# A change to a kernel

A Trainium2 kernel in Tile. Each change is traced through the code before it is run; then its result is given, and at the end why.

## The inputs

From the reference program:

~~~python
D_MODEL = 2048
BATCH = 1
SEQ = 512
DEPTH = 1
N_MIXERS = 2
GRID_W = 64
NA_HEADS = 16
NA_HEAD_DIM = D_MODEL // NA_HEADS
WIN_H = 8
WIN_W = 16
ML_PROJ_FACTOR = 2
ML_INNER = ML_PROJ_FACTOR * D_MODEL
ML_HEADS = 4
ML_HEAD_DIM = ML_INNER // ML_HEADS
ML_QKV_BLOCK = 4
ML_CONV_K = 4
ML_CHUNK = 64
MLP_HIDDEN = 4 * D_MODEL
RMS_EPS = 1e-6
LN_EPS = 1e-5
kernel_name = 'hybrid_natten_mlstm_encoder'
_drawn_inputs = setup_inputs
def setup_inputs(seed: int = 0) -> dict:
    key = jax.random.key(seed)
    ks = iter(jax.random.split(key, 32))
    nrm = lambda shape, s: jax.random.normal(next(ks), shape, jnp.float32) * s
    n_a = (DEPTH + N_MIXERS - 1) // N_MIXERS
    n_m = DEPTH // N_MIXERS
    D, I, NH = D_MODEL, ML_INNER, ML_HEADS
    f_bias = jnp.tile(jnp.linspace(3.0, 6.0, NH, dtype=jnp.float32), 2)
    return {
        'x': nrm((BATCH, SEQ, D), 1.0),
        'norm_mix': 1.0 + nrm((DEPTH, D), 0.02),
        'norm_mlp': 1.0 + nrm((DEPTH, D), 0.02),
        'na_w_qkv': nrm((n_a, D, 3 * D), D ** -0.5),
        'na_q_gain': 1.0 + nrm((n_a, NA_HEAD_DIM), 0.02),
        'na_k_gain': 1.0 + nrm((n_a, NA_HEAD_DIM), 0.02),
        'na_rel_bias': nrm((n_a, NA_HEADS, 2 * WIN_H - 1, 2 * WIN_W - 1), 0.1),
        'na_w_o': nrm((n_a, D, D), D ** -0.5),
        'ml_w_up': nrm((n_m, D, 2 * I), D ** -0.5),
        'ml_conv_w': nrm((n_m, ML_CONV_K, I), ML_CONV_K ** -0.5),
        'ml_conv_b': nrm((n_m, I), 0.02),
        'ml_w_q': nrm((n_m, I // ML_QKV_BLOCK, ML_QKV_BLOCK, ML_QKV_BLOCK), ML_QKV_BLOCK ** -0.5),
        'ml_w_k': nrm((n_m, I // ML_QKV_BLOCK, ML_QKV_BLOCK, ML_QKV_BLOCK), ML_QKV_BLOCK ** -0.5),
        'ml_w_v': nrm((n_m, I // ML_QKV_BLOCK, ML_QKV_BLOCK, ML_QKV_BLOCK), ML_QKV_BLOCK ** -0.5),
        'ml_w_ig': nrm((n_m, 3 * I, 2 * NH), (3 * I) ** -0.5),
        'ml_b_ig': nrm((n_m, 2 * NH), 0.1),
        'ml_w_fg': nrm((n_m, 3 * I, 2 * NH), (3 * I) ** -0.5),
        'ml_b_fg': f_bias[None, :] + nrm((n_m, 2 * NH), 0.1),
        'ml_out_norm': 1.0 + nrm((n_m, I), 0.02),
        'ml_skip': 1.0 + nrm((n_m, I), 0.02),
        'ml_w_down': nrm((n_m, I, D), I ** -0.5),
        'mlp_w1': nrm((DEPTH, D, MLP_HIDDEN), D ** -0.5),
        'mlp_w2': nrm((DEPTH, MLP_HIDDEN, D), MLP_HIDDEN ** -0.5),
    }
def setup_inputs(seed=0):
    import zlib
    import numpy as np
    out = dict(_drawn_inputs(seed))
    spreads = {}
    factors = {'norm_mix': 8.0,
     'norm_mlp': 8.889,
     'na_q_gain': 8.0,
     'na_k_gain': 8.0,
     'na_rel_bias': 3.809}
    for name, (base, spread) in spreads.items():
        noise = np.random.default_rng([zlib.crc32(name.encode()), seed]).standard_normal(out[name].shape)
        drawn = base * np.exp(spread * noise) if base else spread * noise
        out[name] = __import__('jax').numpy.asarray(drawn.astype(out[name].dtype))
    for name, factor in factors.items():
        out[name] = (out[name] * factor).astype(out[name].dtype)
    return out
~~~

## The kernel

This version passes the check below.

~~~python
from contextlib import ExitStack
import numpy as np
import concourse.bass as bass
import concourse.tile as tile
from concourse import mybir
from concourse.masks import make_identity
from concourse._compat import with_exitstack
F32 = mybir.dt.float32
F32R = mybir.dt.float32r
AF = mybir.ActivationFunctionType
ALU = mybir.AluOpType
AX = mybir.AxisListType
P = 128
T = 512
D = 2048
KT = D // P
ROWS, COLS = 8, 64
HEADS = 16
WIN_W = 16
HID = 8192
NCH = HID // D
QB = 4
CPB = COLS // QB
KW = 256
KSTART = (0, 64, 192, 256)
BOFF = (16, 8, 8, 0)
VOFF = (0, 128, 64, 192, 320, 256, 384)
VTILE = ((0, 1), (2, 3), (3, 4), (5, 6))
BW = 48 * ROWS
EPS = 1e-6
SCALE = float(P) ** -0.5
NEG = -3.0e38
def window_masks():
    m = np.full((QB, P, KW), NEG, np.float32)
    for b in range(QB):
        for cl in range(CPB):
            c = b * CPB + cl
            c0 = min(max(c - WIN_W // 2, 0), COLS - WIN_W)
            k0 = c0 - KSTART[b] // ROWS
            m[b, cl * ROWS:(cl + 1) * ROWS, k0 * ROWS:(k0 + WIN_W) * ROWS] = 0.0
    return m
@with_exitstack
def natten_mlp_kernel(ctx, tc, x, norm_mix, norm_mlp, w_qkv, q_gain, k_gain, bias, masks, w_o, w1, w2, out):
    nc = tc.nc
    const = ctx.enter_context(tc.tile_pool(name="const", bufs=1))
    act = ctx.enter_context(tc.tile_pool(name="act", bufs=16))
    res = ctx.enter_context(tc.tile_pool(name="res", bufs=16))
    work = ctx.enter_context(tc.tile_pool(name="work", bufs=32))
    raw = ctx.enter_context(tc.tile_pool(name="raw", bufs=2))
    hl = ctx.enter_context(tc.tile_pool(name="hl", bufs=4))
    small = ctx.enter_context(tc.tile_pool(name="small", bufs=4))
    pmm = ctx.enter_context(tc.tile_pool(name="pmm", bufs=3, space=bass.MemoryType.PSUM))
    pat = ctx.enter_context(tc.tile_pool(name="pat", bufs=5, space=bass.MemoryType.PSUM))
    def wtile(name, dt=F32):
        return work.tile([P, T], dt, tag="w", name=name)
    def bank(name):
        return pat.tile([P, T], F32, tag="b", name=name)
    ident = const.tile([P, P], F32, name="ident")
    make_identity(nc, ident)
    ones = const.tile([P, P], F32, name="ones")
    nc.vector.memset(ones, 1.0 / P)
    ones_r = const.tile([P, P], F32R, name="ones_r")
    nc.vector.tensor_copy(out=ones_r, in_=ones)
    onesd = const.tile([P, P], F32, name="onesd")
    nc.vector.memset(onesd, 1.0 / D)
    onesd_r = const.tile([P, P], F32R, name="onesd_r")
    nc.vector.tensor_copy(out=onesd_r, in_=onesd)
    eps = const.tile([P, 1], F32, name="eps")
    nc.vector.memset(eps, EPS)
    g_mix = const.tile([P, KT], F32, name="g_mix")
    g_mlp = const.tile([P, KT], F32, name="g_mlp")
    g_q = const.tile([P, 1], F32, name="g_q")
    g_k = const.tile([P, 1], F32, name="g_k")
    for dst, src in ((g_mix, norm_mix), (g_mlp, norm_mlp), (g_q, q_gain), (g_k, k_gain)):
        nc.gpsimd.dma_start(out=dst, in_=src.rearrange("(k p) -> p k", p=P))
    x_v = x.rearrange("(r j c) d -> j c r d", r=ROWS, j=QB)
    out_v = out.rearrange("(r j c) d -> j c r d", r=ROWS, j=QB)
    def load_x(n):
        t = raw.tile([P, QB, T], F32, tag="raw", name=f"x_{n}")
        for j in range(QB):
            nc.scalar.dma_start(out=t[:, j, :], in_=x_v[j, :, :, n * T:(n + 1) * T])
        return t
    def transposed(src, cols, name):
        ps = bank(name)
        for j in range(QB):
            nc.tensor.transpose(out=ps[:, j * P:(j + 1) * P], in_=src[:, j, cols], identity=ident)
        return ps
    def split(src, name):
        h = wtile(f"{name}h", F32R)
        l = wtile(f"{name}l", F32R)
        nc.scalar.activation(h, src, AF.Copy)
        nc.vector.tensor_tensor(out=l, in0=src, in1=h.bitcast(F32), op=ALU.subtract)
        return h, l
    def load_w(src, name):
        t = raw.tile([P, KT, P], F32, tag="raw", name=f"w_{name}")
        nc.sync.dma_start(out=t, in_=src.rearrange("(k p) n -> p k n", p=P))
        parts = []
        for i in range(4):
            h = hl.tile([P, 4, P], F32R, tag="wh", name=f"wh_{name}_{i}")
            l = hl.tile([P, 4, P], F32R, tag="wl", name=f"wl_{name}_{i}")
            s = t[:, 4 * i:4 * i + 4, :]
            nc.scalar.activation(h, s, AF.Copy)
            nc.vector.tensor_tensor(out=l, in0=s, in1=h.bitcast(F32), op=ALU.subtract)
            parts.append((h, l))
        return parts
    def product(src, a, name):
        w = load_w(src, name)
        ps = pmm.tile([P, T], F32, tag="mm", name=f"mm_{name}")
        for k in range(KT):
            h, l = w[k // 4]
            ah, al = a[k]
            nc.tensor.matmul(out=ps, lhsT=h[:, k % 4, :], rhs=ah, start=(k == 0), stop=False)
            nc.tensor.matmul(out=ps, lhsT=h[:, k % 4, :], rhs=al, start=False, stop=False)
            nc.tensor.matmul(out=ps, lhsT=l[:, k % 4, :], rhs=ah, start=False, stop=(k == KT - 1))
        return ps
    def rsqrt_mean(sq, ones_t, name, pool_out=None):
        sh, sl = split(sq, f"sq_{name}")
        ms = bank(f"ms_{name}")
        nc.tensor.matmul(out=ms, lhsT=ones_t, rhs=sh, start=True, stop=False)
        nc.tensor.matmul(out=ms, lhsT=ones_t, rhs=sl, start=False, stop=True)
        ln = wtile(f"ln_{name}")
        nc.scalar.activation(ln, ms, AF.Ln, bias=eps)
        y = wtile(f"y_{name}")
        nc.scalar.activation(y, ln, AF.Exp, scale=-0.5)
        u = wtile(f"u_{name}")
        nc.vector.scalar_tensor_tensor(out=u, in0=y, scalar=-0.5, in1=y, op0=ALU.mult, op1=ALU.mult)
        v = wtile(f"v_{name}")
        nc.vector.scalar_tensor_tensor(out=v, in0=ms, scalar=eps, in1=u, op0=ALU.add, op1=ALU.mult)
        r = pool_out if pool_out is not None else wtile(f"r_{name}")
        nc.vector.scalar_tensor_tensor(out=r, in0=v, scalar=1.5, in1=y, op0=ALU.add, op1=ALU.mult)
        return r
    xa = []
    sqa = const.tile([P, T], F32, name="sqa")
    for n in range(4):
        t = load_x(n)
        for m in range(4):
            k = 4 * n + m
            ps = transposed(t, slice(m * P, (m + 1) * P), f"xt_{k}")
            h = act.tile([P, T], F32R, tag="h", name=f"xh_{k}")
            l = act.tile([P, T], F32R, tag="l", name=f"xl_{k}")
            nc.scalar.activation(h, ps, AF.Copy, scale=g_mix[:, k:k + 1])
            nc.vector.scalar_tensor_tensor(out=l, in0=ps, scalar=g_mix[:, k:k + 1], in1=h.bitcast(F32),
                                           op0=ALU.mult, op1=ALU.subtract)
            if k == 0:
                nc.scalar.activation(sqa, ps, AF.Square)
            else:
                sq = wtile(f"xsq_{k}")
                nc.scalar.activation(sq, ps, AF.Square)
                nc.gpsimd.tensor_tensor(out=sqa, in0=sqa, in1=sq, op=ALU.add)
            xa.append((h, l))
    rstd = const.tile([P, T], F32, name="rstd")
    rsqrt_mean(sqa, onesd_r, "x", rstd)
    mask = [wtile(f"mask_{i}") for i in range(2)]
    for i in range(2):
        nc.gpsimd.dma_start(out=mask[i].rearrange("p (b k) -> p b k", b=2),
                            in_=masks[2 * i:2 * i + 2].rearrange("b p k -> p b k"))
    def qk_head(h, off, gain, name):
        ps = product(w_qkv[:, off + h * P:off + (h + 1) * P], xa, f"{name}{h}")
        q = wtile(f"{name}_{h}")
        nc.vector.tensor_tensor(out=q, in0=ps, in1=rstd, op=ALU.mult)
        sq = wtile(f"{name}s_{h}")
        nc.scalar.activation(sq, q, AF.Square)
        r = rsqrt_mean(sq, ones_r, f"{name}{h}")
        qn = wtile(f"{name}n_{h}")
        nc.vector.scalar_tensor_tensor(out=qn, in0=q, scalar=gain, in1=r, op0=ALU.mult, op1=ALU.mult)
        return split(qn, f"{name}n_{h}")
    def v_head(h):
        ps = product(w_qkv[:, 2 * D + h * P:2 * D + (h + 1) * P], xa, f"v{h}")
        vt = wtile(f"vt_{h}")
        nc.vector.tensor_tensor(out=vt, in0=ps, in1=rstd, op=ALU.mult)
        parts = []
        for g in range(2):
            offs = VOFF[4 * g:4 * g + 4]
            n = len(offs) * P
            pv = bank(f"pv_{h}_{g}")
            for i, o in enumerate(offs):
                nc.tensor.transpose(out=pv[:, i * P:(i + 1) * P], in_=vt[:, o:o + P], identity=ident)
            vh = wtile(f"vh_{h}_{g}", F32R)
            vl = wtile(f"vl_{h}_{g}", F32R)
            nc.scalar.activation(vh[:, :n], pv[:, :n], AF.Copy)
            nc.vector.tensor_tensor(out=vl[:, :n], in0=pv[:, :n], in1=vh[:, :n].bitcast(F32), op=ALU.subtract)
            parts.append((vh, vl))
        return parts
    def attend(h, q, k, v):
        bt = wtile(f"bt_{h}")
        nc.gpsimd.dma_start(out=bt[:, :BW], in_=bias[h])
        o = bank(f"o_{h}")
        for pr in range(2):
            bm = wtile(f"bm_{h}_{pr}")
            for i in range(2):
                b = 2 * pr + i
                nc.vector.tensor_tensor(out=bm[:, i * KW:(i + 1) * KW], in0=mask[pr][:, i * KW:(i + 1) * KW],
                                        in1=bt[:, BOFF[b] * ROWS:BOFF[b] * ROWS + KW], op=ALU.add)
            s = bank(f"s_{h}_{pr}")
            for i in range(2):
                b = 2 * pr + i
                qs, ks, os = slice(b * P, (b + 1) * P), slice(KSTART[b], KSTART[b] + KW), slice(i * KW, (i + 1) * KW)
                nc.tensor.matmul(out=s[:, os], lhsT=q[0][:, qs], rhs=k[0][:, ks], start=True, stop=False)
                nc.tensor.matmul(out=s[:, os], lhsT=q[0][:, qs], rhs=k[1][:, ks], start=False, stop=False)
                nc.tensor.matmul(out=s[:, os], lhsT=q[1][:, qs], rhs=k[0][:, ks], start=False, stop=True)
            t = wtile(f"t_{h}_{pr}")
            nc.vector.scalar_tensor_tensor(out=t, in0=s, scalar=SCALE, in1=bm, op0=ALU.mult, op1=ALU.add)
            nm = small.tile([P, 2], F32, tag="nm", name=f"nm_{h}_{pr}")
            nc.vector.tensor_reduce(out=nm, in_=t.rearrange("p (b k) -> p b k", b=2), axis=AX.X, op=ALU.max, negate=True)
            sm = small.tile([P, 2], F32, tag="sm", name=f"sm_{h}_{pr}")
            e = wtile(f"e_{h}_{pr}")
            for i in range(2):
                nc.scalar.activation(e[:, i * KW:(i + 1) * KW], t[:, i * KW:(i + 1) * KW], AF.Exp,
                                     bias=nm[:, i:i + 1], accum_out=sm[:, i:i + 1])
            rs = small.tile([P, 2], F32, tag="rs", name=f"rs_{h}_{pr}")
            nc.vector.reciprocal(out=rs, in_=sm)
            p = wtile(f"p_{h}_{pr}")
            for i in range(2):
                nc.vector.tensor_scalar(out=p[:, i * KW:(i + 1) * KW], in0=e[:, i * KW:(i + 1) * KW],
                                        scalar1=rs[:, i:i + 1], scalar2=None, op0=ALU.mult)
            pt = bank(f"pt_{h}_{pr}")
            for i in range(4):
                nc.tensor.transpose(out=pt[:, i * P:(i + 1) * P], in_=p[:, i * P:(i + 1) * P], identity=ident)
            ph = wtile(f"ph_{h}_{pr}", F32R)
            pl = wtile(f"pl_{h}_{pr}", F32R)
            nc.scalar.activation(ph, pt, AF.Copy)
            nc.vector.tensor_tensor(out=pl, in0=pt, in1=ph.bitcast(F32), op=ALU.subtract)
            for i in range(2):
                b = 2 * pr + i
                qs = slice(b * P, (b + 1) * P)
                for n in range(2):
                    vi = VTILE[b][n]
                    vh, vl = (z[:, (vi % 4) * P:(vi % 4 + 1) * P] for z in v[vi // 4])
                    ks = slice((2 * i + n) * P, (2 * i + n + 1) * P)
                    nc.tensor.matmul(out=o[:, qs], lhsT=vh, rhs=ph[:, ks], start=(n == 0), stop=False)
                    nc.tensor.matmul(out=o[:, qs], lhsT=vh, rhs=pl[:, ks], start=False, stop=False)
                    nc.tensor.matmul(out=o[:, qs], lhsT=vl, rhs=ph[:, ks], start=False, stop=(n == 1))
        r = res.tile([P, T], F32, tag="r", name=f"at_{h}")
        nc.scalar.activation(r, o, AF.Copy)
        return r
    heads = []
    for h in range(HEADS):
        q = qk_head(h, 0, g_q, "q")
        k = qk_head(h, D, g_k, "k")
        v = v_head(h)
        heads.append(attend(h, q, k, v))
    oa = [split(heads[h], f"oa_{h}") for h in range(HEADS)]
    xb = []
    acc = []
    for f in range(KT):
        if f % 4 == 0:
            xr = load_x(f // 4)
        ps = product(w_o[:, f * P:(f + 1) * P], oa, f"o{f}")
        px = transposed(xr, slice((f % 4) * P, (f % 4 + 1) * P), f"xr_{f}")
        xt = small.tile([P, T], F32, tag="xt", name=f"xr_{f}", bufs=1)
        nc.scalar.activation(xt, px, AF.Copy)
        a = res.tile([P, T], F32, tag="r", name=f"acc_{f}")
        nc.vector.tensor_tensor(out=a, in0=ps, in1=xt, op=ALU.add)
        if f == 0:
            nc.scalar.activation(sqa, a, AF.Square)
        else:
            sq = small.tile([P, T], F32, tag="xt", name=f"asq_{f}", bufs=1)
            nc.scalar.activation(sq, a, AF.Square)
            nc.gpsimd.tensor_tensor(out=sqa, in0=sqa, in1=sq, op=ALU.add)
        h = act.tile([P, T], F32R, tag="h", name=f"ah_{f}")
        l = act.tile([P, T], F32R, tag="l", name=f"al_{f}")
        nc.scalar.activation(h, a, AF.Copy, scale=g_mlp[:, f:f + 1])
        nc.vector.scalar_tensor_tensor(out=l, in0=a, scalar=g_mlp[:, f:f + 1], in1=h.bitcast(F32),
                                       op0=ALU.mult, op1=ALU.subtract)
        xb.append((h, l))
        acc.append(a)
    rstd2 = const.tile([P, T], F32, name="rstd2")
    for c in range(NCH):
        ha = []
        for n in range(KT):
            col = (c * KT + n) * P
            ps = product(w1[:, col:col + P], xb, f"h{c}_{n}")
            if c == 0 and n == 0:
                rsqrt_mean(sqa, onesd_r, "a", rstd2)
            z = small.tile([P, T], F32, tag="z", name=f"z_{c}_{n}", bufs=2)
            nc.vector.scalar_tensor_tensor(out=z, in0=ps, scalar=0.0, in1=rstd2, op0=ALU.max, op1=ALU.mult)
            nc.scalar.activation(z, z, AF.Square)
            ha.append(split(z, f"ha_{c}_{n}"))
        for f in range(KT):
            ps = product(w2[c * D:(c + 1) * D, f * P:(f + 1) * P], ha, f"y{c}_{f}")
            nc.vector.tensor_tensor(out=acc[f], in0=acc[f], in1=ps, op=ALU.add)
            if c == NCH - 1:
                py = bank(f"py_{f}")
                for j in range(QB):
                    nc.tensor.transpose(out=py[:, j * P:(j + 1) * P], in_=acc[f][:, j * P:(j + 1) * P], identity=ident)
                y = small.tile([P, QB, P], F32, tag="z", name=f"yo_{f}", bufs=2)
                nc.scalar.activation(y.rearrange("p j d -> p (j d)"), py, AF.Copy)
                for j in range(QB):
                    nc.scalar.dma_start(out=out_v[j, :, :, f * P:(f + 1) * P], in_=y[:, j, :])
def kernel(**inputs):
    import concourse.bacc as bacc
    from concourse.bass_utils import run_bass_kernel_spmd
    a = {k: np.asarray(v) for k, v in inputs.items()}
    rb = a["na_rel_bias"][0]
    wide = np.zeros((HEADS, rb.shape[1], 63), np.float32)
    wide[:, :, 16:47] = rb
    cl = np.arange(CPB)[:, None, None, None]
    r = np.arange(ROWS)[None, :, None, None]
    u = np.arange(48)[None, None, :, None]
    i = np.arange(ROWS)[None, None, None, :]
    bias = wide[:, i - r + 7 + 0 * u + 0 * cl, u - cl + 15 + 0 * r + 0 * i].reshape(HEADS, P, BW)
    ins = {
        "x": a["x"].reshape(T, D),
        "norm_mix": a["norm_mix"].reshape(D),
        "norm_mlp": a["norm_mlp"].reshape(D),
        "w_qkv": a["na_w_qkv"][0],
        "q_gain": a["na_q_gain"].reshape(P),
        "k_gain": a["na_k_gain"].reshape(P),
        "bias": bias,
        "masks": window_masks(),
        "w_o": a["na_w_o"][0],
        "w1": a["mlp_w1"][0],
        "w2": a["mlp_w2"][0],
    }
    nc = bacc.Bacc("TRN2", target_bir_lowering=False, num_devices=1)
    arrays, args = {}, []
    for name, v in ins.items():
        v = np.ascontiguousarray(v)
        arrays[f"in_{name}"] = v
        args.append(nc.dram_tensor(f"in_{name}", v.shape, mybir.dt.from_np(v.dtype), kind="ExternalInput").ap())
    out = nc.dram_tensor("out_0", (T, D), F32, kind="ExternalOutput").ap()
    with tile.TileContext(nc) as tc:
        natten_mlp_kernel(tc, *args, out)
    res = run_bass_kernel_spmd(nc, [arrays], core_ids=[0])
    return res.results[0]["out_0"].reshape(a["x"].shape)
~~~

## The check

Each version is built for the chip and then run in the instruction-level simulator with its race detector on. The run must end, and the outputs must be finite and agree with the reference within bounds. A version can fail by a data race, a semaphore race, a deadlock, NaN or inf, wrong values, a read of memory that it has not written, or a refusal by the build. The simulator fills memory that was never written with NaN and refuses most reads of bytes that still belong to an earlier tile. Tile gives a tile its slot at its first write; tiles of one tag take their slots in the order in which the code first writes them, while other ready work may be reordered; a deadlock over slots is found when the kernel is built.

## Change 1, to the kernel above

~~~diff
--- before.py
+++ after.py
@@ -21,32 +21,33 @@
 NCH = HID // D
 QB = 4
 CPB = COLS // QB
-KW = 256
-KSTART = (0, 64, 192, 256)
-BOFF = (16, 8, 8, 0)
-VOFF = (0, 128, 64, 192, 320, 256, 384)
-VTILE = ((0, 1), (2, 3), (3, 4), (5, 6))
+NPC = 4
+KTP = KT // NPC
 BW = 48 * ROWS
 EPS = 1e-6
 SCALE = float(P) ** -0.5
 NEG = -3.0e38
 def window_masks():
-    m = np.full((QB, P, KW), NEG, np.float32)
-    for b in range(QB):
+    def mask(block, first, width):
+        m = np.full((P, width * ROWS), NEG, np.float32)
         for cl in range(CPB):
-            c = b * CPB + cl
-            c0 = min(max(c - WIN_W // 2, 0), COLS - WIN_W)
-            k0 = c0 - KSTART[b] // ROWS
-            m[b, cl * ROWS:(cl + 1) * ROWS, k0 * ROWS:(k0 + WIN_W) * ROWS] = 0.0
-    return m
+            c0 = min(max(block * CPB + cl - WIN_W // 2, 0), COLS - WIN_W) - first
+            m[cl * ROWS:(cl + 1) * ROWS, c0 * ROWS:(c0 + WIN_W) * ROWS] = 0.0
+        return m
+    return np.concatenate([mask(0, 0, 32), mask(3, 32, 32)], axis=1), mask(1, 0, 48)
+class Unit:
+    def __init__(self, name, src, act, done, early=False):
+        self.name, self.src, self.act, self.done, self.early = name, src, act, done, early
+        self.raw, self.parts, self.ps, self.piece = {}, {}, None, None
 @with_exitstack
-def natten_mlp_kernel(ctx, tc, x, norm_mix, norm_mlp, w_qkv, q_gain, k_gain, bias, masks, w_o, w1, w2, out):
+def natten_mlp_kernel(ctx, tc, x, norm_mix, norm_mlp, w_qkv, q_gain, k_gain, bias, mask_ends, mask_inner,
+                      w_o, w1, w2, out):
     nc = tc.nc
     const = ctx.enter_context(tc.tile_pool(name="const", bufs=1))
-    act = ctx.enter_context(tc.tile_pool(name="act", bufs=16))
-    res = ctx.enter_context(tc.tile_pool(name="res", bufs=16))
+    act = ctx.enter_context(tc.tile_pool(name="act", bufs=KT))
+    res = ctx.enter_context(tc.tile_pool(name="res", bufs=KT))
     work = ctx.enter_context(tc.tile_pool(name="work", bufs=32))
-    raw = ctx.enter_context(tc.tile_pool(name="raw", bufs=2))
+    raw = ctx.enter_context(tc.tile_pool(name="raw", bufs=5))
     hl = ctx.enter_context(tc.tile_pool(name="hl", bufs=4))
     small = ctx.enter_context(tc.tile_pool(name="small", bufs=4))
     pmm = ctx.enter_context(tc.tile_pool(name="pmm", bufs=3, space=bass.MemoryType.PSUM))
@@ -55,238 +56,330 @@
         return work.tile([P, T], dt, tag="w", name=name)
     def bank(name):
         return pat.tile([P, T], F32, tag="b", name=name)
+    def ttile(name):
+        return small.tile([P, T], F32, tag="t", name=name, bufs=1)
+    nc.scalar.preload_act_table_set("natural_log_exp_and_others")
     ident = const.tile([P, P], F32, name="ident")
     make_identity(nc, ident)
-    ones = const.tile([P, P], F32, name="ones")
-    nc.vector.memset(ones, 1.0 / P)
-    ones_r = const.tile([P, P], F32R, name="ones_r")
-    nc.vector.tensor_copy(out=ones_r, in_=ones)
-    onesd = const.tile([P, P], F32, name="onesd")
-    nc.vector.memset(onesd, 1.0 / D)
-    onesd_r = const.tile([P, P], F32R, name="onesd_r")
-    nc.vector.tensor_copy(out=onesd_r, in_=onesd)
+    ones_r = {}
+    for n in (P, D):
+        tmp = ttile(f"ones_{n}")
+        nc.vector.memset(tmp[:, :P], 1.0 / n)
+        ones_r[n] = const.tile([P, P], F32R, name=f"ones_r_{n}")
+        nc.vector.tensor_copy(out=ones_r[n], in_=tmp[:, :P])
     eps = const.tile([P, 1], F32, name="eps")
     nc.vector.memset(eps, EPS)
     g_mix = const.tile([P, KT], F32, name="g_mix")
     g_mlp = const.tile([P, KT], F32, name="g_mlp")
     g_q = const.tile([P, 1], F32, name="g_q")
     g_k = const.tile([P, 1], F32, name="g_k")
-    for dst, src in ((g_mix, norm_mix), (g_mlp, norm_mlp), (g_q, q_gain), (g_k, k_gain)):
+    for dst, src in ((g_mix, norm_mix), (g_q, q_gain), (g_k, k_gain), (g_mlp, norm_mlp)):
         nc.gpsimd.dma_start(out=dst, in_=src.rearrange("(k p) -> p k", p=P))
     x_v = x.rearrange("(r j c) d -> j c r d", r=ROWS, j=QB)
     out_v = out.rearrange("(r j c) d -> j c r d", r=ROWS, j=QB)
-    def load_x(n):
-        t = raw.tile([P, QB, T], F32, tag="raw", name=f"x_{n}")
-        for j in range(QB):
-            nc.scalar.dma_start(out=t[:, j, :], in_=x_v[j, :, :, n * T:(n + 1) * T])
-        return t
-    def transposed(src, cols, name):
+    def transposed(srcs, name):
         ps = bank(name)
-        for j in range(QB):
-            nc.tensor.transpose(out=ps[:, j * P:(j + 1) * P], in_=src[:, j, cols], identity=ident)
+        for j, s in enumerate(srcs):
+            nc.tensor.transpose(out=ps[:, j * P:(j + 1) * P], in_=s, identity=ident)
         return ps
-    def split(src, name):
-        h = wtile(f"{name}h", F32R)
-        l = wtile(f"{name}l", F32R)
+    def pair(in_act, name):
+        if in_act:
+            return (act.tile([P, T], F32R, tag="h", name=f"{name}h"), act.tile([P, T], F32R, tag="l", name=f"{name}l"))
+        return wtile(f"{name}h", F32R), wtile(f"{name}l", F32R)
+    def split(src, name, in_act=False):
+        h, l = pair(in_act, name)
         nc.scalar.activation(h, src, AF.Copy)
         nc.vector.tensor_tensor(out=l, in0=src, in1=h.bitcast(F32), op=ALU.subtract)
         return h, l
-    def load_w(src, name):
-        t = raw.tile([P, KT, P], F32, tag="raw", name=f"w_{name}")
-        nc.sync.dma_start(out=t, in_=src.rearrange("(k p) n -> p k n", p=P))
-        parts = []
-        for i in range(4):
-            h = hl.tile([P, 4, P], F32R, tag="wh", name=f"wh_{name}_{i}")
-            l = hl.tile([P, 4, P], F32R, tag="wl", name=f"wl_{name}_{i}")
-            s = t[:, 4 * i:4 * i + 4, :]
-            nc.scalar.activation(h, s, AF.Copy)
-            nc.vector.tensor_tensor(out=l, in0=s, in1=h.bitcast(F32), op=ALU.subtract)
-            parts.append((h, l))
-        return parts
-    def product(src, a, name):
-        w = load_w(src, name)
-        ps = pmm.tile([P, T], F32, tag="mm", name=f"mm_{name}")
-        for k in range(KT):
-            h, l = w[k // 4]
-            ah, al = a[k]
-            nc.tensor.matmul(out=ps, lhsT=h[:, k % 4, :], rhs=ah, start=(k == 0), stop=False)
-            nc.tensor.matmul(out=ps, lhsT=h[:, k % 4, :], rhs=al, start=False, stop=False)
-            nc.tensor.matmul(out=ps, lhsT=l[:, k % 4, :], rhs=ah, start=False, stop=(k == KT - 1))
-        return ps
-    def rsqrt_mean(sq, ones_t, name, pool_out=None):
-        sh, sl = split(sq, f"sq_{name}")
-        ms = bank(f"ms_{name}")
-        nc.tensor.matmul(out=ms, lhsT=ones_t, rhs=sh, start=True, stop=False)
-        nc.tensor.matmul(out=ms, lhsT=ones_t, rhs=sl, start=False, stop=True)
-        ln = wtile(f"ln_{name}")
-        nc.scalar.activation(ln, ms, AF.Ln, bias=eps)
-        y = wtile(f"y_{name}")
-        nc.scalar.activation(y, ln, AF.Exp, scale=-0.5)
-        u = wtile(f"u_{name}")
-        nc.vector.scalar_tensor_tensor(out=u, in0=y, scalar=-0.5, in1=y, op0=ALU.mult, op1=ALU.mult)
-        v = wtile(f"v_{name}")
-        nc.vector.scalar_tensor_tensor(out=v, in0=ms, scalar=eps, in1=u, op0=ALU.add, op1=ALU.mult)
-        r = pool_out if pool_out is not None else wtile(f"r_{name}")
-        nc.vector.scalar_tensor_tensor(out=r, in0=v, scalar=1.5, in1=y, op0=ALU.add, op1=ALU.mult)
-        return r
+    def split_gain(src, gain, name, in_act=False):
+        h, l = pair(in_act, name)
+        nc.scalar.activation(h, src, AF.Copy, scale=gain)
+        nc.vector.scalar_tensor_tensor(out=l, in0=src, scalar=gain, in1=h.bitcast(F32),
+                                       op0=ALU.mult, op1=ALU.subtract)
+        return h, l
+    side = []
+    pos = [0]
+    def later(lag, fn):
+        side.append((pos[0] + lag, fn))
+    def run_side(until):
+        while True:
+            due = sorted((s for s in side if s[0] <= until), key=lambda s: s[0])
+            if not due:
+                return
+            for s in due:
+                side.remove(s)
+                s[1]()
+    def load_raw(u, i):
+        if u.early:
+            t = work.tile([P, KTP, P], F32, tag="w", name=f"w_{u.name}_{i}")
+            nc.sync.dma_start(out=t, in_=u.src[i * KTP * P:(i + 1) * KTP * P].rearrange("(k p) n -> p k n", p=P))
+            u.raw[i] = t
+        elif i % 2 == 0:
+            t = raw.tile([P, 2 * KTP, P], F32, tag="raw", name=f"w_{u.name}_{i}")
+            nc.sync.dma_start(out=t, in_=u.src[i * KTP * P:(i + 2) * KTP * P].rearrange("(k p) n -> p k n", p=P))
+            u.raw[i], u.raw[i + 1] = t[:, :KTP], t[:, KTP:]
+    def split_raw(u, i):
+        h = hl.tile([P, KTP, P], F32R, tag="wh", name=f"wh_{u.name}_{i}")
+        l = hl.tile([P, KTP, P], F32R, tag="wl", name=f"wl_{u.name}_{i}")
+        s = u.raw.pop(i)
+        nc.scalar.activation(h, s, AF.Copy)
+        nc.vector.tensor_tensor(out=l, in0=s, in1=h.bitcast(F32), op=ALU.subtract)
+        u.parts[i] = (h, l)
+    def multiply(u, i):
+        if u.ps is None:
+            u.ps = pmm.tile([P, T], F32, tag="mm", name=f"mm_{u.name}")
+        h, l = u.parts.pop(i)
+        for kk in range(KTP):
+            k = i * KTP + kk
+            ah, al = u.act[k]
+            nc.tensor.matmul(out=u.ps, lhsT=h[:, kk, :], rhs=ah, start=(k == 0), stop=False)
+            nc.tensor.matmul(out=u.ps, lhsT=h[:, kk, :], rhs=al, start=False, stop=False)
+            nc.tensor.matmul(out=u.ps, lhsT=l[:, kk, :], rhs=ah, start=False, stop=(k == KT - 1))
+    def run(chunks):
+        AHEAD, LOAD = 3, 10
+        loaded = prepared = 0
+        for n, (u, i, before) in enumerate(chunks):
+            if before is not None:
+                before()
+            while loaded < min(n + LOAD + 1, len(chunks)):
+                load_raw(*chunks[loaded][:2])
+                loaded += 1
+            while prepared < min(n + AHEAD + 1, len(chunks)):
+                split_raw(*chunks[prepared][:2])
+                prepared += 1
+            multiply(u, i)
+            pos[0] += 1
+            if u.piece is not None:
+                u.piece(i)
+            if i == NPC - 1 and u.early:
+                later(0, lambda u=u: u.done(u.ps))
+            elif i == NPC - 1:
+                u.done(u.ps)
+            run_side(pos[0])
+    def rsqrt_mean(sq, n, name, r, then, lag=2, in_act=False):
+        sh, sl = split(sq, f"sq_{name}", in_act)
+        def sums():
+            ms = bank(f"ms_{name}")
+            nc.tensor.matmul(out=ms, lhsT=ones_r[n], rhs=sh, start=True, stop=False)
+            nc.tensor.matmul(out=ms, lhsT=ones_r[n], rhs=sl, start=False, stop=True)
+            y = act.tile([P, T], F32, tag="h", name=f"y_{name}") if in_act else wtile(f"y_{name}")
+            nc.scalar.activation(y, ms, AF.Ln, bias=eps)
+            nc.scalar.activation(y, y, AF.Exp, scale=-0.5)
+            nc.vector.scalar_tensor_tensor(out=r, in0=y, scalar=-0.5, in1=y, op0=ALU.mult, op1=ALU.mult)
+            nc.vector.scalar_tensor_tensor(out=r, in0=ms, scalar=eps, in1=r, op0=ALU.add, op1=ALU.mult)
+            nc.vector.scalar_tensor_tensor(out=r, in0=r, scalar=1.5, in1=y, op0=ALU.add, op1=ALU.mult)
+            if then is not None:
+                then()
+        later(lag, sums)
     xa = []
     sqa = const.tile([P, T], F32, name="sqa")
-    for n in range(4):
-        t = load_x(n)
-        for m in range(4):
-            k = 4 * n + m
-            ps = transposed(t, slice(m * P, (m + 1) * P), f"xt_{k}")
-            h = act.tile([P, T], F32R, tag="h", name=f"xh_{k}")
-            l = act.tile([P, T], F32R, tag="l", name=f"xl_{k}")
-            nc.scalar.activation(h, ps, AF.Copy, scale=g_mix[:, k:k + 1])
-            nc.vector.scalar_tensor_tensor(out=l, in0=ps, scalar=g_mix[:, k:k + 1], in1=h.bitcast(F32),
-                                           op0=ALU.mult, op1=ALU.subtract)
-            if k == 0:
-                nc.scalar.activation(sqa, ps, AF.Square)
-            else:
-                sq = wtile(f"xsq_{k}")
-                nc.scalar.activation(sq, ps, AF.Square)
-                nc.gpsimd.tensor_tensor(out=sqa, in0=sqa, in1=sq, op=ALU.add)
-            xa.append((h, l))
-    rstd = const.tile([P, T], F32, name="rstd")
-    rsqrt_mean(sqa, onesd_r, "x", rstd)
-    mask = [wtile(f"mask_{i}") for i in range(2)]
-    for i in range(2):
-        nc.gpsimd.dma_start(out=mask[i].rearrange("p (b k) -> p b k", b=2),
-                            in_=masks[2 * i:2 * i + 2].rearrange("b p k -> p b k"))
-    def qk_head(h, off, gain, name):
-        ps = product(w_qkv[:, off + h * P:off + (h + 1) * P], xa, f"{name}{h}")
-        q = wtile(f"{name}_{h}")
-        nc.vector.tensor_tensor(out=q, in0=ps, in1=rstd, op=ALU.mult)
-        sq = wtile(f"{name}s_{h}")
-        nc.scalar.activation(sq, q, AF.Square)
-        r = rsqrt_mean(sq, ones_r, f"{name}{h}")
-        qn = wtile(f"{name}n_{h}")
-        nc.vector.scalar_tensor_tensor(out=qn, in0=q, scalar=gain, in1=r, op0=ALU.mult, op1=ALU.mult)
-        return split(qn, f"{name}n_{h}")
-    def v_head(h):
-        ps = product(w_qkv[:, 2 * D + h * P:2 * D + (h + 1) * P], xa, f"v{h}")
-        vt = wtile(f"vt_{h}")
-        nc.vector.tensor_tensor(out=vt, in0=ps, in1=rstd, op=ALU.mult)
-        parts = []
-        for g in range(2):
-            offs = VOFF[4 * g:4 * g + 4]
-            n = len(offs) * P
-            pv = bank(f"pv_{h}_{g}")
-            for i, o in enumerate(offs):
-                nc.tensor.transpose(out=pv[:, i * P:(i + 1) * P], in_=vt[:, o:o + P], identity=ident)
-            vh = wtile(f"vh_{h}_{g}", F32R)
-            vl = wtile(f"vl_{h}_{g}", F32R)
-            nc.scalar.activation(vh[:, :n], pv[:, :n], AF.Copy)
-            nc.vector.tensor_tensor(out=vl[:, :n], in0=pv[:, :n], in1=vh[:, :n].bitcast(F32), op=ALU.subtract)
-            parts.append((vh, vl))
-        return parts
-    def attend(h, q, k, v):
-        bt = wtile(f"bt_{h}")
-        nc.gpsimd.dma_start(out=bt[:, :BW], in_=bias[h])
-        o = bank(f"o_{h}")
-        for pr in range(2):
-            bm = wtile(f"bm_{h}_{pr}")
-            for i in range(2):
-                b = 2 * pr + i
-                nc.vector.tensor_tensor(out=bm[:, i * KW:(i + 1) * KW], in0=mask[pr][:, i * KW:(i + 1) * KW],
-                                        in1=bt[:, BOFF[b] * ROWS:BOFF[b] * ROWS + KW], op=ALU.add)
-            s = bank(f"s_{h}_{pr}")
-            for i in range(2):
-                b = 2 * pr + i
-                qs, ks, os = slice(b * P, (b + 1) * P), slice(KSTART[b], KSTART[b] + KW), slice(i * KW, (i + 1) * KW)
-                nc.tensor.matmul(out=s[:, os], lhsT=q[0][:, qs], rhs=k[0][:, ks], start=True, stop=False)
-                nc.tensor.matmul(out=s[:, os], lhsT=q[0][:, qs], rhs=k[1][:, ks], start=False, stop=False)
-                nc.tensor.matmul(out=s[:, os], lhsT=q[1][:, qs], rhs=k[0][:, ks], start=False, stop=True)
-            t = wtile(f"t_{h}_{pr}")
-            nc.vector.scalar_tensor_tensor(out=t, in0=s, scalar=SCALE, in1=bm, op0=ALU.mult, op1=ALU.add)
-            nm = small.tile([P, 2], F32, tag="nm", name=f"nm_{h}_{pr}")
-            nc.vector.tensor_reduce(out=nm, in_=t.rearrange("p (b k) -> p b k", b=2), axis=AX.X, op=ALU.max, negate=True)
-            sm = small.tile([P, 2], F32, tag="sm", name=f"sm_{h}_{pr}")
-            e = wtile(f"e_{h}_{pr}")
-            for i in range(2):
-                nc.scalar.activation(e[:, i * KW:(i + 1) * KW], t[:, i * KW:(i + 1) * KW], AF.Exp,
-                                     bias=nm[:, i:i + 1], accum_out=sm[:, i:i + 1])
-            rs = small.tile([P, 2], F32, tag="rs", name=f"rs_{h}_{pr}")
-            nc.vector.reciprocal(out=rs, in_=sm)
-            p = wtile(f"p_{h}_{pr}")
-            for i in range(2):
-                nc.vector.tensor_scalar(out=p[:, i * KW:(i + 1) * KW], in0=e[:, i * KW:(i + 1) * KW],
-                                        scalar1=rs[:, i:i + 1], scalar2=None, op0=ALU.mult)
-            pt = bank(f"pt_{h}_{pr}")
-            for i in range(4):
-                nc.tensor.transpose(out=pt[:, i * P:(i + 1) * P], in_=p[:, i * P:(i + 1) * P], identity=ident)
-            ph = wtile(f"ph_{h}_{pr}", F32R)
-            pl = wtile(f"pl_{h}_{pr}", F32R)
-            nc.scalar.activation(ph, pt, AF.Copy)
-            nc.vector.tensor_tensor(out=pl, in0=pt, in1=ph.bitcast(F32), op=ALU.subtract)
-            for i in range(2):
-                b = 2 * pr + i
-                qs = slice(b * P, (b + 1) * P)
-                for n in range(2):
-                    vi = VTILE[b][n]
-                    vh, vl = (z[:, (vi % 4) * P:(vi % 4 + 1) * P] for z in v[vi // 4])
-                    ks = slice((2 * i + n) * P, (2 * i + n + 1) * P)
-                    nc.tensor.matmul(out=o[:, qs], lhsT=vh, rhs=ph[:, ks], start=(n == 0), stop=False)
-                    nc.tensor.matmul(out=o[:, qs], lhsT=vh, rhs=pl[:, ks], start=False, stop=False)
-                    nc.tensor.matmul(out=o[:, qs], lhsT=vl, rhs=ph[:, ks], start=False, stop=(n == 1))
-        r = res.tile([P, T], F32, tag="r", name=f"at_{h}")
-        nc.scalar.activation(r, o, AF.Copy)
-        return r
-    heads = []
+    rstd = const.tile([P, T], F32, tag="rstd", name="rstd")
+    def add_squares(k, src, sq):
+        nc.scalar.activation(sqa if k == 0 else sq, src, AF.Square)
+        if k:
+            nc.gpsimd.tensor_tensor(out=sqa, in0=sqa, in1=sq, op=ALU.add)
+    xt = {}
+    def load_x(n):
+        for j in range(QB):
+            xt[n, j] = wtile(f"x_{n}_{j}")
+            nc.scalar.dma_start(out=xt[n, j], in_=x_v[j, :, :, n * T:(n + 1) * T])
+    def enter_x(n):
+        def go():
+            for m in range(KTP):
+                k = n * KTP + m
+                ps = transposed([xt[n, j][:, m * P:(m + 1) * P] for j in range(QB)], f"xt_{k}")
+                xa.append(split_gain(ps, g_mix[:, k:k + 1], f"x{k}", in_act=True))
+                add_squares(k, ps, wtile(f"xsq_{k}") if k else None)
+            if n == 3:
+                rsqrt_mean(sqa, D, "x", rstd, None)
+        return go
+    masks = [wtile("mask_ends"), wtile("mask_inner")]
+    bts = {}
+    def load_bias(h):
+        if h < HEADS:
+            bts[h] = wtile(f"bt_{h}")
+            nc.gpsimd.dma_start(out=bts[h][:, :BW], in_=bias[h])
+    oa = [None] * HEADS
+    class Head:
+        def __init__(self, h):
+            self.h = h
+        def qk_done(self, which, gain):
+            def done(ps):
+                name = f"{which}{self.h}"
+                q = wtile(f"{name}r")
+                nc.vector.tensor_tensor(out=q, in0=ps, in1=rstd, op=ALU.mult)
+                sq = wtile(f"{name}s")
+                nc.scalar.activation(sq, q, AF.Square)
+                r = wtile(f"{name}n")
+                def then():
+                    nc.vector.scalar_tensor_tensor(out=r, in0=q, scalar=gain, in1=r, op0=ALU.mult, op1=ALU.mult)
+                    setattr(self, which, split(r, name))
+                rsqrt_mean(sq, P, name, r, then)
+            return done
+        def v_done(self, ps):
+            h = self.h
+            self.vt = wtile(f"vt_{h}")
+            nc.vector.tensor_tensor(out=self.vt, in0=ps, in1=rstd, op=ALU.mult)
+            self.bm = [wtile(f"bm_{h}_{i}") for i in range(2)]
+            bt = bts.pop(h)
+            me, mi = masks
+            nc.vector.tensor_tensor(out=self.bm[0][:, :256], in0=me[:, :256], in1=bt[:, 128:384], op=ALU.add)
+            nc.vector.tensor_tensor(out=self.bm[0][:, 256:], in0=me[:, 256:], in1=bt[:, 0:256], op=ALU.add)
+            nc.vector.tensor_tensor(out=self.bm[1][:, :BW], in0=mi[:, :BW], in1=bt[:, :BW], op=ALU.add)
+            load_bias(h + 1)
+            self.p = {}
+            later(1, self.values)
+            later(1, lambda: self.scores(0, ((0, 0, 256, 0), (3, 256, 256, 256))))
+            later(2, lambda: self.scores(1, ((1, 0, 384, 0),)))
+            later(3, lambda: self.scores(2, ((2, 128, 384, 0),)))
+            later(6, self.probabilities)
+            later(8, self.mix)
+        def values(self):
+            pv = transposed([self.vt[:, j * P:(j + 1) * P] for j in range(QB)], f"pv_{self.h}")
+            self.v = split(pv, f"v{self.h}")
+        def scores(self, n, blocks):
+            h, width = self.h, sum(w for _, _, w, _ in blocks)
+            s = bank(f"s_{h}_{n}")
+            for b, k0, w, o in blocks:
+                q, k = ([z[:, b * P:(b + 1) * P] for z in self.q], [z[:, k0:k0 + w] for z in self.k])
+                nc.tensor.matmul(out=s[:, o:o + w], lhsT=q[0], rhs=k[0], start=True, stop=False)
+                nc.tensor.matmul(out=s[:, o:o + w], lhsT=q[0], rhs=k[1], start=False, stop=False)
+                nc.tensor.matmul(out=s[:, o:o + w], lhsT=q[1], rhs=k[0], start=False, stop=True)
+            m = len(blocks)
+            t = wtile(f"t_{h}_{n}")
+            nc.vector.scalar_tensor_tensor(out=t[:, :width], in0=s[:, :width], scalar=SCALE,
+                                           in1=self.bm[min(n, 1)][:, :width], op0=ALU.mult, op1=ALU.add)
+            st = small.tile([P, 6], F32, tag="st", name=f"st_{h}_{n}", bufs=8)
+            nc.vector.tensor_reduce(out=st[:, 0:m], in_=t[:, :width].rearrange("p (b k) -> p b k", b=m),
+                                    axis=AX.X, op=ALU.max, negate=True)
+            for i, (_, _, w, o) in enumerate(blocks):
+                nc.scalar.activation(t[:, o:o + w], t[:, o:o + w], AF.Exp, bias=st[:, i:i + 1],
+                                     accum_out=st[:, 2 + i:3 + i])
+            nc.vector.reciprocal(out=st[:, 4:4 + m], in_=st[:, 2:2 + m])
+            for i, (b, _, w, o) in enumerate(blocks):
+                nc.vector.tensor_scalar(out=t[:, o:o + w], in0=t[:, o:o + w], scalar1=st[:, 4 + i:5 + i],
+                                        scalar2=None, op0=ALU.mult)
+                self.p[b] = t[:, o:o + w]
+        def probabilities(self):
+            h, p = self.h, self.p
+            tiles = ((1, (0, 1, 2)), (2, (1, 2, 3)), (0, (0, 1)), (3, (2, 3)))
+            first = (0, 0, 1, 2)
+            self.pt = []
+            ps = None
+            for n, blocks in tiles:
+                if n != 3:
+                    ps, o = bank(f"pt_{h}_{n}"), 0
+                o0 = o
+                for b in blocks:
+                    k = (n - first[b]) * P
+                    nc.tensor.transpose(out=ps[:, o:o + P], in_=p[b][:, k:k + P], identity=ident)
+                    o += P
+                self.pt.append((n, blocks[0] * P, o0, o))
+                if n != 0:
+                    ph = wtile(f"ph_{h}_{n}", F32R)
+                    pl = wtile(f"pl_{h}_{n}", F32R)
+                    nc.scalar.activation(ph[:, :o], ps[:, :o], AF.Copy)
+                    nc.vector.tensor_tensor(out=pl[:, :o], in0=ps[:, :o], in1=ph[:, :o].bitcast(F32), op=ALU.subtract)
+                    if n == 3:
+                        self.pt[2] += (ph, pl)
+                    self.pt[-1] += (ph, pl)
+        def mix(self):
+            h = self.h
+            o = bank(f"o_{h}")
+            vh, vl = self.v
+            for i, (n, q0, o0, o1, ph, pl) in enumerate(self.pt):
+                dst = o[:, q0:q0 + o1 - o0]
+                vs = slice(n * P, (n + 1) * P)
+                last = i == len(self.pt) - 1
+                nc.tensor.matmul(out=dst, lhsT=vh[:, vs], rhs=ph[:, o0:o1], start=(i == 0), stop=False, skip_group_check=True)
+                nc.tensor.matmul(out=dst, lhsT=vh[:, vs], rhs=pl[:, o0:o1], start=False, stop=False, skip_group_check=True)
+                nc.tensor.matmul(out=dst, lhsT=vl[:, vs], rhs=ph[:, o0:o1], start=False, stop=last, skip_group_check=True)
+            r = res.tile([P, T], F32, tag="r", name=f"at_{h}")
+            nc.scalar.activation(r, o, AF.Copy)
+            heads_out.append(r)
+            if h == HEADS - 1:
+                enter_heads(h, HEADS)
+    heads_out = []
+    def enter_heads(h0, h1):
+        for h in range(h0, h1):
+            oa[h] = split(heads_out[h], f"oa_{h}", in_act=True)
+    head_units = []
     for h in range(HEADS):
-        q = qk_head(h, 0, g_q, "q")
-        k = qk_head(h, D, g_k, "k")
-        v = v_head(h)
-        heads.append(attend(h, q, k, v))
-    oa = [split(heads[h], f"oa_{h}") for h in range(HEADS)]
-    xb = []
-    acc = []
-    for f in range(KT):
-        if f % 4 == 0:
-            xr = load_x(f // 4)
-        ps = product(w_o[:, f * P:(f + 1) * P], oa, f"o{f}")
-        px = transposed(xr, slice((f % 4) * P, (f % 4 + 1) * P), f"xr_{f}")
-        xt = small.tile([P, T], F32, tag="xt", name=f"xr_{f}", bufs=1)
-        nc.scalar.activation(xt, px, AF.Copy)
-        a = res.tile([P, T], F32, tag="r", name=f"acc_{f}")
-        nc.vector.tensor_tensor(out=a, in0=ps, in1=xt, op=ALU.add)
-        if f == 0:
-            nc.scalar.activation(sqa, a, AF.Square)
-        else:
-            sq = small.tile([P, T], F32, tag="xt", name=f"asq_{f}", bufs=1)
-            nc.scalar.activation(sq, a, AF.Square)
-            nc.gpsimd.tensor_tensor(out=sqa, in0=sqa, in1=sq, op=ALU.add)
-        h = act.tile([P, T], F32R, tag="h", name=f"ah_{f}")
-        l = act.tile([P, T], F32R, tag="l", name=f"al_{f}")
-        nc.scalar.activation(h, a, AF.Copy, scale=g_mlp[:, f:f + 1])
-        nc.vector.scalar_tensor_tensor(out=l, in0=a, scalar=g_mlp[:, f:f + 1], in1=h.bitcast(F32),
-                                       op0=ALU.mult, op1=ALU.subtract)
-        xb.append((h, l))
-        acc.append(a)
-    rstd2 = const.tile([P, T], F32, name="rstd2")
+        hd = Head(h)
+        early = h == 0
+        head_units.append([
+            Unit(f"q{h}", w_qkv[:, h * P:(h + 1) * P], xa, hd.qk_done("q", g_q), early),
+            Unit(f"k{h}", w_qkv[:, D + h * P:D + (h + 1) * P], xa, hd.qk_done("k", g_k), early),
+            Unit(f"v{h}", w_qkv[:, 2 * D + h * P:2 * D + (h + 1) * P], xa, hd.v_done, early),
+        ])
+    head_units[-1][2].piece = lambda i: enter_heads(i * KTP, min((i + 1) * KTP, HEADS - 1))
+    xb, acc, xr = [], [], {}
+    def o_done(f):
+        def done(ps):
+            px = transposed([xr[f][:, j * P:(j + 1) * P] for j in range(QB)], f"px_{f}")
+            t = ttile(f"xt_{f}")
+            nc.scalar.activation(t, px, AF.Copy)
+            a = res.tile([P, T], F32, tag="r", name=f"acc_{f}")
+            nc.vector.tensor_tensor(out=a, in0=ps, in1=t, op=ALU.add)
+            xb.append(split_gain(a, g_mlp[:, f:f + 1], f"a{f}"))
+            add_squares(f, a, ttile(f"asq_{f}") if f else None)
+            acc.append(a)
+            if f == KT - 1:
+                rsqrt_mean(sqa, D, "a", rstd2, None, lag=3, in_act=True)
+        return done
+    rstd2 = rstd
+    def load_xr(f):
+        def go():
+            xr[f] = raw.tile([P, T], F32, tag="xr", name=f"xr_{f}", bufs=1)
+            for j in range(QB):
+                nc.sync.dma_start(out=xr[f][:, j * P:(j + 1) * P], in_=x_v[j, :, :, f * P:(f + 1) * P])
+        return go
+    o_units = [Unit(f"o{f}", w_o[:, f * P:(f + 1) * P], oa, o_done(f)) for f in range(KT)]
+    ha = {}
+    def h_done(c, n):
+        def done(ps):
+            z = ttile(f"z_{c}_{n}")
+            nc.vector.scalar_tensor_tensor(out=z, in0=ps, scalar=0.0, in1=rstd2, op0=ALU.max, op1=ALU.mult)
+            nc.scalar.activation(z, z, AF.Square)
+            ha[c].append(split(z, f"ha_{c}_{n}", in_act=True))
+        return done
+    def y_done(c, f):
+        def done(ps):
+            nc.vector.tensor_tensor(out=acc[f], in0=acc[f], in1=ps, op=ALU.add)
+            if c < NCH - 1:
+                return
+            py = transposed([acc[f][:, j * P:(j + 1) * P] for j in range(QB)], f"py_{f}")
+            y = ttile(f"y_{f}")
+            nc.scalar.activation(y, py, AF.Copy)
+            for j in range(QB):
+                nc.scalar.dma_start(out=out_v[j, :, :, f * P:(f + 1) * P], in_=y[:, j * P:(j + 1) * P])
+        return done
+    mlp_units = []
     for c in range(NCH):
-        ha = []
+        ha[c] = []
         for n in range(KT):
             col = (c * KT + n) * P
-            ps = product(w1[:, col:col + P], xb, f"h{c}_{n}")
-            if c == 0 and n == 0:
-                rsqrt_mean(sqa, onesd_r, "a", rstd2)
-            z = small.tile([P, T], F32, tag="z", name=f"z_{c}_{n}", bufs=2)
-            nc.vector.scalar_tensor_tensor(out=z, in0=ps, scalar=0.0, in1=rstd2, op0=ALU.max, op1=ALU.mult)
-            nc.scalar.activation(z, z, AF.Square)
-            ha.append(split(z, f"ha_{c}_{n}"))
+            mlp_units.append(Unit(f"h{c}_{n}", w1[:, col:col + P], xb, h_done(c, n)))
         for f in range(KT):
-            ps = product(w2[c * D:(c + 1) * D, f * P:(f + 1) * P], ha, f"y{c}_{f}")
-            nc.vector.tensor_tensor(out=acc[f], in0=acc[f], in1=ps, op=ALU.add)
-            if c == NCH - 1:
-                py = bank(f"py_{f}")
-                for j in range(QB):
-                    nc.tensor.transpose(out=py[:, j * P:(j + 1) * P], in_=acc[f][:, j * P:(j + 1) * P], identity=ident)
-                y = small.tile([P, QB, P], F32, tag="z", name=f"yo_{f}", bufs=2)
-                nc.scalar.activation(y.rearrange("p j d -> p (j d)"), py, AF.Copy)
-                for j in range(QB):
-                    nc.scalar.dma_start(out=out_v[j, :, :, f * P:(f + 1) * P], in_=y[:, j, :])
+            mlp_units.append(Unit(f"y{c}_{f}", w2[c * D:(c + 1) * D, f * P:(f + 1) * P], ha[c], y_done(c, f)))
+    for n in range(4):
+        load_x(n)
+    chunks = []
+    for i in range(NPC):
+        for n, u in enumerate(head_units[0]):
+            before = enter_x(0) if i + n == 0 else enter_x(i + 1) if n == 1 and i < NPC - 1 else None
+            chunks.append((u, i, before))
+    for us in head_units[1:]:
+        chunks += [(u, i, None) for u in us for i in range(NPC)]
+    chunks += [(u, i, None) for u in o_units[:3] for i in range(NPC - 1)]
+    for f, u in enumerate(o_units):
+        chunks += [(u, i, load_xr(f) if i == NPC - 1 else None) for i in range(NPC - 1 if f < 3 else 0, NPC)]
+    chunks += [(u, i, None) for u in mlp_units for i in range(NPC)]
+    nc.gpsimd.dma_start(out=masks[0], in_=mask_ends)
+    nc.gpsimd.dma_start(out=masks[1][:, :BW], in_=mask_inner)
+    load_bias(0)
+    run(chunks)
+    run_side(1 << 30)
 def kernel(**inputs):
     import concourse.bacc as bacc
     from concourse.bass_utils import run_bass_kernel_spmd
@@ -299,6 +392,7 @@
     u = np.arange(48)[None, None, :, None]
     i = np.arange(ROWS)[None, None, None, :]
     bias = wide[:, i - r + 7 + 0 * u + 0 * cl, u - cl + 15 + 0 * r + 0 * i].reshape(HEADS, P, BW)
+    mask_ends, mask_inner = window_masks()
     ins = {
         "x": a["x"].reshape(T, D),
         "norm_mix": a["norm_mix"].reshape(D),
@@ -307,7 +401,8 @@
         "q_gain": a["na_q_gain"].reshape(P),
         "k_gain": a["na_k_gain"].reshape(P),
         "bias": bias,
-        "masks": window_masks(),
+        "mask_ends": mask_ends,
+        "mask_inner": mask_inner,
         "w_o": a["na_w_o"][0],
         "w1": a["mlp_w1"][0],
         "w2": a["mlp_w2"][0],
~~~

### Trace

1. Hunks in order.
- Constants: `KW`, `KSTART`, `BOFF`, `VOFF` and `VTILE` go. `NPC = 4` and `KTP = 4` arrive.
- Masks: `window_masks` returns [128,512] and [128,384].
- Pools: `raw` has 5 bufs of [P,8,P] plus tag "xr" (1). Tags "t" (1) and "st" (8) replace xt, z, nm, sm and rs.
- Driver: `load_raw`, `split_raw`, `multiply`, `run`, and the `side` queue of delayed closures.
- `rsqrt_mean` is in place and delayed, and `rstd2 = rstd`.
- Attention: widths 256/256/384/384. `mix` accumulates by key tile with one start.
- o projection: o0..o2 are opened early. `oa` and `ha` move to pool `act`, `xb` moves to `work`.
- Host: two mask inputs.

2. Do masks and bias match the old windows? Block 1 has columns 16..31, so c0 is 8..23 and the last key column is 38, below 48. Block 2 has c0 24..39, which relative to key column 16 is 8..23, the same mask. Block 3 has c0 40..48, less 32 is 8..16, and 16+16=32 fits. The bias index is key column − 16b + 16: block 0 gives 16 (`bt[:, 128:384]`), block 1 gives 0−16+16=0, block 2 gives 16−32+16=0, block 3 gives 32−48+16=0. The old `BOFF` gives the same mapping (block 1: key 8, offset 8). Closed.

3. Do probabilities meet the right keys? With `first = (0,0,1,2)`, tile 1 takes b0 at 128, b1 at 128, b2 at 0. Tile 2 takes b1 at 256, b2 at 128, b3 at 0. Tile 0 takes b0 and b1 at 0. Tile 3 takes b2 at 256 and b3 at 128. Every source lies in its 256 or 384 width. `self.pt` is ordered 1,2,0,3, so `self.pt[2] += (ph, pl)` reaches n=0, and n=3 carries o0=256, o1=512 in the shared bank. Closed.

4. `mix` has one start for four overlapping regions. The first matmul writes o[:,0:384] with start. By the Trainium skill's PSUM page it clears the written bits over the whole 2 KiB bank, then sets columns 0..383. Tile 2 writes 128..511 without start: 128..383 add, 384..511 have clear bits and overwrite. Tiles 0 and 3 then add. Block 0 gets tiles 1,0; block 1 gets 1,2,0; block 2 gets 1,2,3; block 3 gets 2,3. That is complete. Only the last matmul has `stop`, and all of them carry `skip_group_check=True`. In `scores(0)` the second start at 256 comes after group 0 has finished; data survives a bit clear.

5. Start-up order. `enter_x(0)` precedes chunk 0, and `enter_x(1)`, `(2)`, `(3)` precede chunks 1, 4 and 7. `multiply` needs xa 4..7 at chunk 3, 8..11 at 6, 12..15 at 9. `enter_x(3)` runs at pos 7, so the x sums are due at 9, after chunk 8. q0's `done` comes at pos 10 and reads `rstd` after its write. q0 sums are due at 12, listed before v0's `done` (stable sort); k0 sums at 13 were listed before `scores(0)`. So `self.q` and `self.k` exist. In later heads k sums come 2 chunks before v is done. Closed.

6. Work slots (32). Before the run: 16 x + 2 masks + 1 bias = 19. `enter_x(0)` adds 3 xsq, 22. x_0 and xsq are then released and 11 early weights load: 12+3+11=26. Next trip releases four more x. Steady state at v+6: masks 2, bias 1, v 2, t 3, ph/pl 6, plus about eight for the next q: about 22. At the handover `mix` of head 15 is at v15+8, while `o_done(0)` is after chunk v15+10; masks and bias were last read at v15 done. `xb` then takes all 32, and later nothing writes tag "w": `rsqrt_mean` for "a" uses `in_act=True`, z uses "t", ha uses `act`. Closed.

7. Act slots (16 each). oa_0..3 are written in `piece(0)`, after v15's multiply 0, the last reader of xa 0..3. `piece(3)` takes heads 12..14; head 14's mix was at v14+8, four chunks earlier. oa_15 comes at v15+8. o0..o2 run pieces 0..2 at v15+1..+9, needing only k≤11; o0 piece 3 is chunk +10 and finds oa_15. sq_a and y_a add two "h" tiles to ha 0..15, giving 18; sq_a and y_a have their last reads in `sums` at o15+3, before h0_0's done at +4. ha of c=1 begins after y0_15 has read ha of c=0. Closed.

8. Raw slots (5). In steady state, loading chunk n+10 with splits through n+2 leaves 4 live tiles, so the new one is fifth. Do the opened o units overfill? With o0:0 as chunk 0 the order is o0 0-2, o1 3-5, o2 6-8, then piece 3 at 9, 10, 11, o3 from 12. The load of o3's second tile (index 14) is at n=4 with splits through 6. Live are o0b, o1b, o2a, o2b, o3a: five, so this load is a sixth and must wait. What releases one? Split 7 frees o2a. It needs an hl slot from multiply 3, which needs no new load. Likewise o4a waits for split 9 (multiply 5), o4b for split 10 (multiply 6), o5a for split 11 (multiply 7), o5b for split 13 (multiply 9).

9. Could the sync queue close a cycle through xr? xr_0 may sit behind o4b, which needs split 10 and multiply 6, none needing xr. `o_done(0)` then frees the pmm bank that o3 needs. xr_1 needs the px_0 transposes, already issued. No cycle; only a delay.

10. PSUM and hl. pmm has three banks: o0, o1, o2 open together, and o3 waits for `o_done(0)`. Head 0 opens q0, k0, v0 likewise, and q1 follows their done calls. wh/wl hold n..n+3, four of four. Each `bank` tile is consumed within its own function, so 5 suffice.

11. In-place forms. `r` = −0.5y², then (ms+eps)r, then (r+1.5)y equals the old chain. `y` goes Ln then Exp in place with equal patterns. `rstd` is overwritten after head 15's last read at v15 done. Each `st` column read is written first: 0..m−1, 2.., 4... For width 384, columns 384..511 of `t` and `ph` are never read.

12. SBUF sum in bytes: act 65536, res 32768, work 65536, raw 20480+2048, hl 16384, small 2048+256, const 512+1024+4096+224=5856. Total 210912, against about 208 KiB. It fits, and the old total was larger. The two `ones_r` tiles have different names; were they to share a slot, the build would suffer, but explicit names speak for distinct tags. `preload_act_table_set` has no printed body; the skill confirms a set holding both exp and ln, and Copy and Square are cheap fillers.

13. Operands: GpSimd touches only SBUF. PSUM writes by ScalarE or VectorE do not occur. Each VectorE instruction takes one PSUM tensor. F32R operands come from `activation` or `tensor_tensor` outputs.

14. Weighing: no fault was found. The riskiest access is `mix` writing columns 384..511 without a start of its own, closed by the first matmul's bank-wide clear; next is the sixth raw tile, closed by split 7 being independent of it. The residue is behaviour around group checks, tags and the preload call. The forecast is a pass.

Verdict before the run: it passes the check (chance of passing: 82 in 100).

### Result

The version passed the check.

## Why change 1 passed

A near version deadlocked:

~~~text
DeadlockException: Deadlock detected!
Tile sq_ah_7467 (needed by I-7469, InstActivation from kernel.py::91) is waiting for a slot of tag 'w' of pool 'work' (bufs=32); all of that tag's slots are held by a0h_6216, a0l_6217, a10h_7010, a10l_7011, a11h_7100, a11l_7101, a12h_7190, a12l_7191, a13h_7280, a13l_7281, a14h_7370, a14l_7371, a15h_7460, a15l_7461, a1h_6253, a1l_6254, a2h_6290, a2l_6291, a3h_6380, a3l_6381, a4h_6470, a4l_6471, a5h_6560, a5l_6561, a6h_6650, a6l_6651, a7h_6740, a7l_6741, a8h_6830, a8l_6831, a9h_6920, a9l_6921.
[cut]
~~~

From that version to this one:

~~~diff
--- before.py
+++ after.py
@@ -152,14 +152,16 @@
             if u.piece is not None:
                 u.piece(i)
-            if i == NPC - 1:
+            if i == NPC - 1 and u.early:
+                later(0, lambda u=u: u.done(u.ps))
+            elif i == NPC - 1:
                 u.done(u.ps)
             run_side(pos[0])
-    def rsqrt_mean(sq, n, name, r, then, lag=2):
-        sh, sl = split(sq, f"sq_{name}")
+    def rsqrt_mean(sq, n, name, r, then, lag=2, in_act=False):
+        sh, sl = split(sq, f"sq_{name}", in_act)
         def sums():
             ms = bank(f"ms_{name}")
             nc.tensor.matmul(out=ms, lhsT=ones_r[n], rhs=sh, start=True, stop=False)
             nc.tensor.matmul(out=ms, lhsT=ones_r[n], rhs=sl, start=False, stop=True)
-            y = wtile(f"y_{name}")
+            y = act.tile([P, T], F32, tag="h", name=f"y_{name}") if in_act else wtile(f"y_{name}")
             nc.scalar.activation(y, ms, AF.Ln, bias=eps)
             nc.scalar.activation(y, y, AF.Exp, scale=-0.5)
@@ -324,5 +326,5 @@
             acc.append(a)
             if f == KT - 1:
-                rsqrt_mean(sqa, D, "a", rstd2, None, lag=3)
+                rsqrt_mean(sqa, D, "a", rstd2, None, lag=3, in_act=True)
         return done
     rstd2 = rstd
@@ -366,5 +368,6 @@
     for i in range(NPC):
         for n, u in enumerate(head_units[0]):
-            chunks.append((u, i, enter_x(i) if n == 0 else None))
+            before = enter_x(0) if i + n == 0 else enter_x(i + 1) if n == 1 and i < NPC - 1 else None
+            chunks.append((u, i, before))
     for us in head_units[1:]:
         chunks += [(u, i, None) for u in us for i in range(NPC)]
~~~

The tightest place is the end of the o projection. `xb.append(split_gain(a, ...))` keeps 16 h and 16 l tiles in tag "w", exactly `work` with `bufs=32`, and `multiply` reads them until the last w1 unit.

In the near version `rsqrt_mean(sqa, D, "a", rstd2, None, lag=3)` still split `sqa` through `wtile`. The message shows `sq_ah_7467` waiting while a0h..a15l hold all 32 slots. The readers that would release them include the w1 products. Each w1 unit's PSUM bank is freed by `h_done`, which needs `rstd2`, which needs `sq_ah`: a cycle over slots.

This version passes `in_act=True`, so `sq_ah`, `sq_al` and `y_a` go to pool `act`. There the oa tiles had their last reads in o15's multiply, issued before `o_done(15)`. `sums` runs three chunks later and h0_0's `done` four chunks later, so ha can reuse those slots.

The deciding rule, that a tile waits for a slot of its tag until a holder is released, comes from the message and the Tile notes. The other edits (deferred early `done`, earlier `enter_x`) are not in the message; their effect alone is not run.

On a chip. No chip run of this version is shown, and a pass in the simulator leaves that open.

The trace in hindsight. The forecast was right. Steps 6 and 7 decided it: "`xb` then takes all 32, and later nothing writes tag "w"", with 18 "h" tiles against 16 slots closed by their last reads.

False, step 13: "F32R operands come from `activation` or `tensor_tensor` outputs". The l half in `split_gain` comes from `scalar_tensor_tensor`, and `ones_r` from `tensor_copy`. Also "Each VectorE instruction takes one PSUM tensor": at most one; `reciprocal` on `st` takes none.

Step 12 guessed at the tags of `ones_r` and at the unprinted `preload_act_table_set`; step 14 at the group checks. The pass settles that these build and run. Step 6's "about 22" is an estimate; the pass shows only that the slots sufficed. The 210912-byte sum recounts correctly.

To carry over. When a change parks long-lived tiles in a shared tag, count whether they fill its `bufs` exactly, then list every later first write to that tag and check that none must happen before those tiles' last readers can finish.
